# A change to a kernel

A Trainium2 kernel in raw Bass. Each change is traced through the code before it is run; then its result is given, and at the end why.

## The inputs

From the reference program:

~~~python
D_MODEL = 1024
BATCH = 1
SEQ = 256
DEPTH = 2
HEAD_DIM = 64
N_HEADS = D_MODEL // HEAD_DIM
N_KV_GROUPS = 2
HEADS_PER_GROUP = N_HEADS // N_KV_GROUPS
KV_DIM = N_KV_GROUPS * HEAD_DIM
CMP_BLOCK = 32
CMP_STRIDE = 16
CMP_HIDDEN = 256
SEL_BLOCK = 64
N_SELECT = 16
WINDOW = 512
Q_BLOCK = 128
SEL_FORCE = 100.0
ROPE_THETA = 10000.0
SCALE = HEAD_DIM ** -0.5
LRU_WIDTH = D_MODEL
LRU_HEADS = 16
LRU_BLOCK = LRU_WIDTH // LRU_HEADS
LRU_C = 8.0
CONV_WIDTH = 4
SSM_INNER = D_MODEL
SSM_HEAD_DIM = 64
SSM_HEADS = SSM_INNER // SSM_HEAD_DIM
SSM_GROUPS = 2
SSM_STATE = 128
SSM_CHUNK = 128
SSM_CONV_DIM = SSM_INNER + 2 * SSM_GROUPS * SSM_STATE
PEER_HEADS = 8
PEER_KEYS = 128
PEER_EXPERTS = PEER_KEYS * PEER_KEYS
PEER_QUERY_DIM = 256
PEER_HALF = PEER_QUERY_DIM // 2
PEER_TOPK = 16
PEER_CHUNK = 128
N_BRANCH = 3
IN_COLS = sum(IN_SIZES)
EPS = 1e-6
NEG = -1e30
kernel_name = 'hybrid_nsa_rglru_ssd_peer'
~~~

The reference program's inputs, by name, type and shape:

~~~text
x: float32 [1, 256, 1024]
positions: int32 [1, 256]
mix_norm_g: float32 [2, 1024]
w_in: float32 [2, 1024, 9536]
q_norm_g: float32 [2, 64]
k_norm_g: float32 [2, 64]
cmp_pe_k: float32 [2, 32, 64]
cmp_pe_v: float32 [2, 32, 64]
cmp_k_w1: float32 [2, 2048, 256]
cmp_k_w2: float32 [2, 256, 64]
cmp_v_w1: float32 [2, 2048, 256]
cmp_v_w2: float32 [2, 256, 64]
lru_conv_w: float32 [2, 4, 1024]
lru_conv_b: float32 [2, 1024]
lru_w_r: float32 [2, 16, 64, 64]
lru_b_r: float32 [2, 1024]
lru_w_i: float32 [2, 16, 64, 64]
lru_b_i: float32 [2, 1024]
lru_lambda: float32 [2, 1024]
ssm_conv_w: float32 [2, 4, 1536]
ssm_conv_b: float32 [2, 1536]
ssm_dt_bias: float32 [2, 16]
ssm_a_log: float32 [2, 16]
ssm_d: float32 [2, 16]
ssm_norm_g: float32 [2, 1024]
w_branch: float32 [2, 3, 1024, 1024]
w_out: float32 [2, 1024, 1024]
ffn_norm_g: float32 [2, 1024]
peer_w_q: float32 [2, 1024, 2048]
peer_sub_keys: float32 [2, 8, 2, 128, 128]
peer_u: float32 [2, 16384, 1024]
peer_v: float32 [2, 16384, 1024]
~~~

## The kernel

This version passes the check below. Parts that the changes do not touch are left out, as marked.

~~~python
from contextlib import ExitStack
import numpy as np
import concourse.bass as bass
from concourse import mybir
ALU = mybir.AluOpType
ACT = mybir.ActivationFunctionType
F32 = mybir.dt.float32
I32 = mybir.dt.int32
U32 = mybir.dt.uint32
F32R = mybir.dt.float32r
AX = mybir.AxisListType.X
P = 128
D = 1024
S = 256
L = 2
NT = S // P
KT = D // P
DH = 64
G = 2
NP = 8
NCMP = 15
CROWS = 31
EPS = 1e-6
SCALE = DH ** -0.5
NEG = -1e30
HALF = DH // 2
FX = 12
CONV = 4
PAD = CONV - 1
SH = 16
PH = 8
TOPK = 16
NKEY = 128
KV0, KV1, Q0, LX0, LG0, XBC0, Z0 = 0, 1, 2, 4, 6, 8, 11
W1K, W1V, MG0 = 13, 14, 15
BR0, OUT0, PQ0 = 21, 27, 29
GROUPS = 33
PIECES = 2 * GROUPS
WCOL = 2048
RING = 4
HIS = 3
UNSPLIT = range(2 * W1K, 2 * MG0)
SHARED = range(2 * BR0, 2 * BR0 + 11)
KV_COLS = 832
VC, VS, VW, GATE, DTC = 384, 512, 640, 768, 816
_vec = {}
_at = 0
for _name, _n in (("mix_g", 8), ("conv_w", 32), ("conv_b", 8), ("b_r", 8), ("b_i", 8), ("lam", 8),
                  ("xconv_w", 48), ("xconv_b", 12), ("ssm_g", 8), ("pe", 32)):
    _vec[_name] = (_at, _at + _n)
    _at += _n
VEC = _at
LRU_W = 2 * KT * P
W2 = 2 * 2 * DH
SMALL = VEC + LRU_W + W2
ROW_DTB, ROW_ALOG, ROW_D, ROW_QG, ROW_KG, ROWS = 0, 16, 32, 48, 112, 176
C_ID, C_UP, C_STRICT, C_CAUSAL, C_CMPB, C_CMPM, C_INV, C_IOTA, CONSTS = (
    0, 128, 256, 384, 640, 672, 704, 736, 864)
TWO_PI = 2 * np.pi
PI_A = 6.28125
PI_B = float(np.float32(np.float32(round((TWO_PI - PI_A) * 2 ** 21)) / 2 ** 21))
PI_C = float(TWO_PI - PI_A - PI_B)
ROUND = 1.5 * 2 ** 23
# ... lines 64 to 70 stand in the diff
    c = np.zeros((P, CONSTS), np.float32)
    k, j = np.arange(P)[:, None], np.arange(P)[None, :]
    c[:, C_ID:C_ID + P] = k == j
    c[:, C_UP:C_UP + P] = k <= j
    c[:, C_STRICT:C_STRICT + P] = k > j
    c[:, C_CAUSAL + P:C_CAUSAL + 2 * P] = np.where(j > k, NEG, 0)
    for t in range(NT):
        end = 16 * np.arange(NCMP)[None, :] + 31
        ok = end <= k + t * P
        c[:, C_CMPB + 16 * t:C_CMPB + 16 * t + NCMP] = np.where(ok, 0, NEG)
        c[:, C_CMPM + 16 * t:C_CMPM + 16 * t + NCMP] = ok
    c[:, C_INV:C_INV + HALF] = np.float32(10000.0) ** (-np.arange(HALF, dtype=np.float32) / HALF)
    c[:, C_IOTA:C_IOTA + NKEY] = np.arange(NKEY)
    return c
class Chain:
    def __init__(self, eng, sem):
        self.eng, self.sem, self.n = eng, sem, 0
    def add(self, ins):
        ins.then_inc(self.sem, 1)
        self.n += 1
    def settle(self):
        self.eng.wait_ge(self.sem, self.n)
    def link(self, ins):
        self.add(ins)
        self.settle()
def over(ap, n):
    return ap.unsqueeze(2).to_broadcast([ap.shape[0], ap.shape[1], n])
def times(ap, n):
    return ap.unsqueeze(1).to_broadcast([ap.shape[0], n, ap.shape[1]])
def trunk(nc, x_in, pos_tok, pos_row, const, wstream, small, rows, ffn_row, subkeys, xstream, out):
    V, A, PE, PO = nc.vector, nc.scalar, nc.tensor, nc.gpsimd
    with ExitStack() as ctx:
        def sb(name, shape, dt=F32, where=ctx):
            return where.enter_context(nc.sbuf_tensor(name, shape, dt))
        sems = {}
        def sem(name):
            sems[name] = ctx.enter_context(nc.semaphore(name))
            return sems[name]
        bank = [ctx.enter_context(nc.psum_tensor(f"bank{i}", [P, 512], F32)) for i in range(8)]
        cst = sb("cst", [P, CONSTS])
        ident = cst[:, C_ID:C_ID + P]
        upper = cst[:, C_UP:C_UP + P]
        strict = cst[:, C_STRICT:C_STRICT + P]
        x = sb("x", [P, NT, D])
        featH, featL = sb("featH", [P, KT, S], F32R), sb("featL", [P, KT, S], F32R)
        rope_c = sb("rope_c", [P, NT, DH])
        rope_s = sb("rope_s", [P, NT, DH])
        not_reset = sb("not_reset", [P, S])
        is_reset = sb("is_reset", [P, S])
        eps = sb("eps", [P, 1])
        st = sb("st", [P, 64])
        layer_at = nc.sbuf_base
        s_in = sem("inputs_loaded")
        s_setup = sem("setup")
        loaded = [sem(f"weights_loaded_{i}") for i in range(RING)]
        s_small = sem("small_loaded")
        s_rows = sem("rows_loaded")
        s_subk = sem("subkeys_loaded")
        s_dve, s_act, s_pool = sem("dve_chain"), sem("act_chain"), sem("pool_chain")
        s_hi, s_lo_pool, s_lo_dve = sem("weight_hi"), sem("weight_lo_pool"), sem("weight_lo_dve")
        s_proj, s_evac = sem("unit_multiplied"), sem("unit_taken")
        s_y0, s_y1 = sem("branch_hi"), sem("branch_split")
        s_ssq, s_nrm, s_nt, s_ntev = sem("norm_root"), sem("x_normed"), sem("x_turned"), sem("xT_taken")
        s_kr, s_krt = sem("k_squares"), sem("k_root")
        s_qr, s_qrt = sem("q_squares"), sem("q_root")
# ... lines 136 to 164 left out
        s_chosen, s_gt, s_gttk = sem("experts_chosen"), sem("choice_turned"), sem("choiceT_taken")
        s_xl = [sem(f"expert_weights_loaded_{i}") for i in range(XR)]
        s_xhi, s_xlo_pool, s_xlo_dve = sem("expert_weight_hi"), sem("expert_weight_lo_pool"), sem("expert_weight_lo_dve")
        s_xu, s_uev, s_gated = sem("expert_unit_multiplied"), sem("expert_gelu"), sem("expert_gated")
        s_hot, s_wp, s_wa = sem("one_hots"), sem("one_hots_weighted_pool"), sem("one_hots_weighted_act")
        s_gates = sem("gates_spread")
        s_gev_v, s_gev_a = sem("gates_taken_dve"), sem("gates_taken_act")
        s_phi, s_plo, s_xffn = sem("probs_hi"), sem("probs_lo"), sem("x_ffn")
        s_store = sem("stored")
        with ExitStack() as tmp:
            pt = sb("pt", [P, NT], I32, tmp)
            ptf = sb("ptf", [P, NT], F32, tmp)
            pr = sb("pr", [P, S], I32, tmp)
            prf = sb("prf", [P, S], F32, tmp)
            ang = sb("ang", [P, NT, HALF], F32, tmp)
            turn = sb("turn", [P, 2, NT, HALF], F32, tmp)
            arg = sb("arg", [P, 2, NT, HALF], F32, tmp)
            trig = sb("trig", [P, 2, NT, HALF], F32, tmp)
            with nc.Block(no_gpsimd_drain=True) as block:
                @block.sync
                def _(sp):
                    sp.dma_start(cst[:], const).then_inc(s_in, 16)
# ... lines 187 to 190 left out
                def _(dve):
# ... lines 192 to 198 left out
                    ch.link(V.tensor_tensor(ang[:], over(ptf[:], HALF),
                                            times(cst[:, C_INV:C_INV + HALF], NT), ALU.mult))
# ... lines 201 to 231 left out
        with nc.Fori(0, L) as layer:
# ... lines 233 to 257 left out
            def lo_count(u):
                return sum(on_pool(v) == on_pool(u) for v in range(u + 1) if v not in UNSPLIT)
# ... lines 260 to 270 left out
            def three_passes(o, s_hi_lo, m_hi_lo, first, last):
                PE.matmul(o, s_hi_lo[0], m_hi_lo[0], start=first, stop=False)
                PE.matmul(o, s_hi_lo[0], m_hi_lo[1], start=False, stop=False)
                return PE.matmul(o, s_hi_lo[1], m_hi_lo[0], start=False, stop=last)
# ... lines 275 to 294 left out
            with mix:
# ... lines 296 to 332 left out
                with nc.Block(no_gpsimd_drain=True) as block:
# ... lines 334 to 377 left out
                    def _(act):
# ... lines 379 to 383 left out
                        def take(u, dst, func=ACT.Copy, cols=256):
                            act.wait_ge(s_proj, u + 1)
                            A.activation(dst, bank[u % NB][:, 0:2 * cols].rearrange("p (f s) -> p f s", f=2),
# ... lines 387 to 411 left out
                        for n in range(4):
                            take(2 * LG0 + n, lgT[:, 2 * n:2 * n + 2, :], ACT.Gelu_apprx_tanh)
# ... lines 414 to 441 left out
                    def _(dve):
# ... lines 443 to 450 left out
                        for t in range(NT):
                            for h in range(2):
                                dve.wait_ge(s_nt, 2 * t + h + 1)
                                at = (slice(None), slice(4 * h, 4 * h + 4), slice(t * P, (t + 1) * P))
# ... lines 455 to 511 left out
                        def conv(dst, src, n, w, b, tiles):
                            for k in range(CONV):
                                for f in tiles:
                                    wk = w[:, k * n + f:k * n + f + 1]
                                    if k == 0:
                                        ins = V.tensor_scalar(dst[:, f, :], src[:, f, 0:S], wk, b[:, f:f + 1], ALU.mult, ALU.add)
                                    else:
                                        ins = V.scalar_tensor_tensor(dst[:, f, :], src[:, f, k:k + S], wk, dst[:, f, :],
# ... lines 520 to 549 left out
                with mid:
# ... lines 551 to 591 left out
                    with nc.Block(no_gpsimd_drain=True) as block:
# ... lines 593 to 597 left out
                        def _(pe):
# ... lines 599 to 618 left out
                            for u in UNSPLIT:
# ... lines 620 to 623 left out
                                for r in range(8):
# ... lines 625 to 627 left out
                                    mm = PE.matmul(o, pe_col[:, 16 * j + q:16 * j + q + 1].to_broadcast([P, CROWS]), w1[:, r, :],
# ... lines 629 to 802 left out
                        def _(act):
# ... lines 804 to 827 left out
                            A.activation(chid[:], bank[7][0:CROWS, :], ACT.Gelu_apprx_tanh).then_inc(s_chg, 1)
# ... lines 829 to 950 left out
                        def _(dve):
# ... lines 952 to 969 left out
                            def cmp_max(t):
# ... lines 971 to 974 left out
                                for g in range(G):
                                    V.scalar_tensor_tensor(pg[:, :, g, 0:NCMP],
                                                           bank[2 + g][:, 0:P].rearrange("p (i c) -> p i c", i=NP)[:, :, 0:NCMP],
                                                           SCALE, times(cst[:, C_CMPB + 16 * t:C_CMPB + 16 * t + NCMP], NP),
# ... lines 979 to 982 left out
                            def cmp_probs(t):
# ... lines 984 to 989 left out
                                V.tensor_tensor(pcv, pcv, times(cst[:, C_CMPM + 16 * t:C_CMPM + 16 * t + NCMP], 2 * NP),
                                                ALU.mult).then_inc(s_cp, 1)
                            def row_max(n):
# ... lines 993 to 997 left out
                                mask = cst[:, C_CAUSAL + P:C_CAUSAL + 2 * P] if t == 0 else cst[:, C_CAUSAL:C_CAUSAL + 2 * P]
# ... lines 999 to 1064 left out
                            def gated(c, g):
                                n = 2 * c + g
                                yh = yt.rearrange("p (h d) -> p h d", h=8)
                                dch.link(V.tensor_tensor(yh, xh[c][:, 8 * g:8 * g + 8, :],
                                                         over(row[:, ROW_D + 8 * g:ROW_D + 8 * g + 8], DH), ALU.mult))
                                dve.wait_ge(s_yd, 4 * c + 2 * g + 2)
                                V.tensor_tensor(yt, yt, bank[4 + g][:], ALU.add).then_inc(s_ydtk, 1)
                                dve.wait_ge(s_ydtk, n + 1)
                                if c:
                                    dve.wait_ge(s_yo, g + 1)
                                    dch.link(V.tensor_tensor(yt2.rearrange("p (h d) -> p h d", h=8),
                                                             bank[g][:].rearrange("p (h d) -> p h d", h=8),
                                                             over(ssd_e[:, 1, 8 * g:8 * g + 8], DH), ALU.mult))
                                    dch.link(V.tensor_tensor(yt, yt, yt2, ALU.add))
                                z = tok_z[:, c, g * 512:(g + 1) * 512]
                                V.tensor_tensor(z, z, yt, ALU.mult).then_inc(s_zy, 1)
                                dve.wait_ge(s_zy, n + 1)
# ... lines 1082 to 1094 left out
                            gated(0, 0)
                            gated(0, 1)
# ... lines 1097 to 1102 left out
                            gated(1, 0)
                            gate_branch(4)
                            gated(1, 1)
# ... lines 1106 to 1111 left out
                            for n in range(4):
                                t, h = n // 2, n % 2
                                at = (slice(None), slice(4 * h, 4 * h + 4), slice(t * P, (t + 1) * P))
# ... lines 1115 to 1127 left out
                with nc.Block(no_gpsimd_drain=True) as block:
# ... lines 1129 to 1145 left out
                    def _(dve):
                        for n in range(8, 12):
                            q = n % 4
                            dst, second, third = (mgT[:, 8 * b + 2 * q:8 * b + 2 * q + 2, :] for b in range(3))
                            dch.link(V.tensor_tensor(dst, dst, second, ALU.add))
# ... lines 1151 to 1154 left out
                            dch.link(V.tensor_tensor(dst, dst, third, ALU.add))
                            dch.link(V.tensor_copy(opH[:, 2 * q:2 * q + 2, :], dst))
                            dch.add(V.tensor_tensor(opL[:, 2 * q:2 * q + 2, :], dst,
# ... lines 1158 to 1168 left out
            late_at = layer_at + EXPERT_SMALL + 4 * EARLY * S
            key_at = layer_at + EXPERT_SMALL + 4 * NKEY * S - 4 * NT * 16 * P
            s_key = nc.alloc_sbuf_tensor_at("s_key", [P, NT, 16, P], F32, offset=key_at)
            xr_hi = nc.alloc_sbuf_tensor_at("xr_hi", [P, XR, D], F32R, offset=layer_at)
            xr = nc.alloc_sbuf_tensor_at("xr", [P, XR, D], F32, offset=layer_at + 4 * XR * D)
            xr_lo = nc.alloc_sbuf_tensor_at("xr_lo", [P, XR, D], F32R, offset=layer_at + 4 * XR * D)
            assert (PIECES - 4) % RING == 2 and 2 * XR * D == RING * WCOL
            def x_load(sp, m):
                if m >= XR:
                    sp.wait_ge(s_xu, m - XR + 1)
                else:
                    sp.wait_ge(s_proj, PIECES - 4 + m // 2 + 1)
                sp.dma_start(xr[:, m % XR], xstream[bass.ds(layer * (2 * NKEY) + m, 1)].rearrange("a p c -> (a p) c")
                             ).then_inc(s_xl[m % XR], 16)
            def x_hi(act, m):
                if m >= 2 * NKEY:
                    return
                act.wait_ge(s_xl[m % XR], 16 * (m // XR + 1))
                if m >= XR:
                    act.wait_ge(s_xu, m - XR + 1)
                A.activation(xr_hi[:, m % XR], xr[:, m % XR], ACT.Copy).then_inc(s_xhi, 1)
            def x_lo(eng, m):
                eng.wait_ge(s_xhi, m + 1)
                (PO if m < NKEY else V).tensor_tensor(
                    xr_lo[:, m % XR], xr[:, m % XR], xr_hi[:, m % XR].bitcast(F32), ALU.subtract
                ).then_inc(s_xlo_pool if m < NKEY else s_xlo_dve, 1)
            ffn = ExitStack()
            with ffn:
# ... lines 1197 to 1200 left out
                with ExitStack() as tmp:
                    qpT = sb("qpT", [P, 16, S], F32, tmp)
                    g_row = sb("g_row", [P, D], F32, tmp)
                    sq = sb("sq", [P, D], F32, tmp)
                    with nc.Block(no_gpsimd_drain=True) as block:
                        @block.sync
                        def _(sp):
# ... lines 1208 to 1213 left out
                            for m in range(XR):
                                x_load(sp, m)
                        @block.scalar
                        def _(act):
                            for t in range(NT):
                                ach.link(A.activation(sq[:], x[:, t, :], ACT.Square, accum_out=st[:, t:t + 1]))
                            A.activation(st[:, 2:4], st[:, 0:2], ACT.Sqrt, bias=eps[:], scale=1 / D).then_inc(s_hrt, 1)
                            for n in range(8):
                                act.wait_ge(s_proj, QU + n + 1)
                                A.activation(qpT[:, 2 * n:2 * n + 2, :],
                                             bank[(QU + n) % 4][:].rearrange("p (f s) -> p f s", f=2), ACT.Copy).then_inc(s_evac, 1)
                                split_hi(act, QU + n + HIS)
                            for n in range(8):
                                act.wait_ge(s_ps, n + 1)
                                A.activation(s_key[:, n // 4, 4 * (n % 4):4 * (n % 4) + 4, :],
                                             bank[4 + n % 2][:].rearrange("p (f s) -> p f s", f=4), ACT.Copy).then_inc(s_psev, 1)
                            act.wait_ge(s_proj, PIECES)
                            for m in range(XR - 1):
                                x_hi(act, m)
                            act.wait_ge(s_psev, 8)
                        @block.gpsimd
                        def _(pool):
                            for m in range(XR - 1):
                                x_lo(pool, m)
                        @block.vector
                        def _(dve):
                            dve.wait_ge(s_hrt, 1)
                            dve.wait_ge(s_hrow, 16)
                            dch.link(V.reciprocal(st[:, 4:6], st[:, 2:4]))
                            for t in range(NT):
                                V.scalar_tensor_tensor(h_tok[:, t, :], x[:, t, :], st[:, 4 + t:5 + t], g_row[:],
                                                       ALU.mult, ALU.mult).then_inc(s_hn, 1)
                            for n in range(4):
                                t, h = n // 2, n % 2
                                dve.wait_ge(s_ht, n + 1)
                                at = (slice(None), slice(4 * h, 4 * h + 4), slice(t * P, (t + 1) * P))
                                ht = bank[6 + h][:].rearrange("p (f s) -> p f s", f=4)
                                dch.link(V.tensor_copy(featH[at], ht))
                                V.tensor_tensor(featL[at], ht, featH[at].bitcast(F32), ALU.subtract).then_inc(s_htev, 1)
                            for n in range(8):
                                split_lo(dve, QU + n + HIS)
                        @block.tensor
                        def _(pe):
                            for n in range(4):
                                t, h = n // 2, n % 2
                                pe.wait_ge(s_hn, t + 1)
                                if n >= 2:
                                    pe.wait_ge(s_htev, n - 1)
                                for j in range(4):
                                    tr = PE.transpose(bank[6 + h][:, j * P:(j + 1) * P],
                                                      h_tok[:, t, (4 * h + j) * P:(4 * h + j + 1) * P], ident)
                                tr.then_inc(s_ht, 1)
                            pe.wait_ge(s_htev, 4)
                            for n in range(8):
                                if n >= 4:
                                    pe.wait_ge(s_evac, EV1 + n - 3)
                                feature_unit(pe, QU + n, feat, 4)
                            pe.wait_ge(s_subk, 16)
                            pe.wait_ge(s_evac, EV1 + 8)
                            for n in range(8):
                                t = n // 4
                                if n >= 2:
                                    pe.wait_ge(s_psev, n - 1)
                                for j in range(4):
                                    hx = 4 * (n % 4) + j
                                    mm = PE.matmul(bank[4 + n % 2][:, j * P:(j + 1) * P], qpT[:, hx, t * P:(t + 1) * P],
                                                   subk[:, hx, :], start=True, stop=True)
                                mm.then_inc(s_ps, 1)
            wide.close()
# ... lines 1283 to 1289 stand in the diff
                acts_at = nc.sbuf_base
                assert acts_at + 4 * EARLY * S == late_at
                acts = sb("acts", [P, NKEY, S], F32, tmp)
                QUARTER = NKEY // 4
                acts_lo = [nc.alloc_sbuf_tensor_at(f"acts_lo_{q}", [P, QUARTER, S], F32R, offset=acts_at + 4 * q * QUARTER * S)
                           for q in range(4)]
                free_at = [late_at]
                def early_sb(name, shape, dt=F32):
                    t = nc.alloc_sbuf_tensor_at(name, [P] + shape, dt, offset=free_at[0])
                    free_at[0] += 4 * int(np.prod(shape))
                    assert free_at[0] <= key_at
                    return t
                cand = early_sb("cand", [PH, 256])
                place = early_sb("place", [STEPS, 16])
                top_v, top_iu, top_i = early_sb("top_v", [16, TOPK]), early_sb("top_iu", [16, TOPK], U32), early_sb("top_i", [16, TOPK])
                cut = early_sb("cut", [256])
                best, pos = early_sb("best", [PH, TOPK]), early_sb("pos", [PH, TOPK], U32)
                part, partf = early_sb("part", [STEPS], U32), early_sb("partf", [STEPS])
# ... lines 1308 to 1332 stand in the diff
                    @block.sync
                    def _(sp):
                        for m in range(XR, 2 * NKEY):
                            x_load(sp, m)
                    @block.tensor
# ... lines 1338 to 1345 stand in the diff
                                mm = three_passes(b, [a[:, k, :] for a in w], [a[:, k, :] for a in feat],
                                                  k == 0, k == KT - 1)
# ... lines 1348 to 1354 stand in the diff
                                        tr = PE.transpose(bank[t][:, j * P:(j + 1) * P], sel[:, t, j, :], ident)
                                    tr.then_inc(s_gt, 1)
                        for g in range(GT):
# ... lines 1358 to 1372 stand in the diff
                        for i in range(NKEY):
                            pe.wait_ge(s_plo, i // 2 + 1)
                            pe.wait_ge(s_xlo_dve, i + 1)
                            m = VU + i
                            for t in range(NT):
                                ph = p_hi[:, pslot(i // 2), i % 2, t * P:(t + 1) * P]
                                pl = acts_lo[i // QUARTER][:, i % QUARTER, t * P:(t + 1) * P]
                                for p, w, first, last in ((ph, xr_hi, True, False), (ph, xr_lo, False, False), (pl, xr_hi, False, True)):
                                    for h in range(2):
                                        mm = PE.matmul(bank[2 * t + h][:], p, w[:, m % XR, h * 512:(h + 1) * 512],
                                                       start=first and i == 0, stop=last and i == NKEY - 1)
# ... lines 1384 to 1427 stand in the diff
                        for i in range(NKEY):
                            if i % 2 == 0:
                                p_hi_pair(i // 2 + 1)
# ... lines 1431 to 1447 stand in the diff
                            s = s_key[:, t, hx, :]
                            c = cut[:, 0:P]
                            dch.link(V.max(top_v[:, hx, 0:8], s))
                            dch.add(V.max_index(top_iu[:, hx, 0:8], top_v[:, hx, 0:8], s))
                            dch.link(V.match_replace(c, top_v[:, hx, 0:8], s, -3e38))
                            dch.link(V.max(top_v[:, hx, 8:16], c))
                            dch.add(V.max_index(top_iu[:, hx, 8:16], top_v[:, hx, 8:16], c))
                        def candidates():
                            dch.settle()
                            dch.add(V.tensor_copy(top_i[:], top_iu[:]))
                            tv = top_v[:].rearrange("p (h x) k -> p h x k", x=2)
                            for h in range(PH):
                                dch.add(V.tensor_tensor(cand[:, h, :].rearrange("p (a b) -> p a b", a=TOPK),
                                                        over(tv[:, h, 0, :], TOPK), times(tv[:, h, 1, :], TOPK), ALU.add))
                            dch.settle()
                        def pair_top(h):
                            s = cand[:, h, :]
                            dch.link(V.max(best[:, h, 0:8], s))
                            dch.add(V.max_index(pos[:, h, 0:8], best[:, h, 0:8], s))
                            dch.link(V.match_replace(cut[:], best[:, h, 0:8], s, -3e38))
                            dch.link(V.max(best[:, h, 8:16], cut[:]))
                            dch.add(V.max_index(pos[:, h, 8:16], best[:, h, 8:16], cut[:]))
                        def chosen(t):
                            dch.settle()
                            V.tensor_tensor(gate_rows(t), best[:], over(best[:, :, 0], TOPK), ALU.subtract).then_inc(s_cand, 1)
                            pf = pos[:].rearrange("p h k -> p (h k)")
                            ti = top_i[:].rearrange("p (h x) k -> p h x k", x=2)
                            for half in range(2):
                                dch.link(V.tensor_scalar(part[:], pf, (4, 15)[half], None,
                                                         (ALU.logical_shift_right, ALU.bitwise_and)[half]))
                                dch.link(V.tensor_copy(partf[:], part[:]))
                                dch.link(V.tensor_tensor(place[:], over(partf[:], 16), times(cst[:, C_IOTA:C_IOTA + 16], STEPS),
                                                         ALU.is_equal))
                                for h in range(PH):
                                    hh = place[:, h * TOPK:(h + 1) * TOPK, :]
# ... lines 1483 to 1488 stand in the diff
                            candidates()
                            for h in range(PH):
                                pair_top(h)
                            chosen(t)
                        dve.sem_inc(s_cand, 1)
                        for t in range(NT):
                            dve.wait_ge(s_gexp, t + 1)
                            dch.link(V.tensor_reduce(gs[:, t, 0, :], gate_rows(t), AX, ALU.add))
                            dch.link(V.reciprocal(gs[:, t, 1, :], gs[:, t, 0, :]))
                            dch.link(V.tensor_tensor(gate_rows(t), gate_rows(t), over(gs[:, t, 1, :], TOPK), ALU.mult))
                        dve.sem_inc(s_chosen, 1)
                        for t in range(NT):
                            dve.wait_ge(s_gt, t + 1)
# ... lines 1502 to 1539 stand in the diff
                                p_lo_pair(i // 2 + 1)
                            if i + XR - 1 < NKEY:
                                x_lo(dve, VU + i + XR - 1)
                        dve.wait_ge(s_xu, 2 * NKEY)
                        for t in range(NT):
                            for h in range(2):
                                xv = x[:, t, h * 512:(h + 1) * 512]
                                V.tensor_tensor(xv, xv, bank[2 * t + h][:], ALU.add).then_inc(s_xffn, 1)
                        dve.wait_ge(s_xffn, 4)
            clear()
        with nc.Block(no_gpsimd_drain=True) as block:
            @block.sync
            def _(sp):
                sp.dma_start(out.rearrange("(t p) d -> p t d", p=P), x[:]).then_inc(s_store, 16)
                sp.wait_ge(s_store, 16)
def _tiles(w):
    k, n = w.shape
    return w.reshape(k // P, P, n).transpose(1, 0, 2).reshape(P, -1)
def _vectors(v):
    return v.reshape(-1, P).T
def _layout(a):
    heads = [g * NP + i for i in range(NP) for g in range(G)]
    q_cols = np.concatenate([np.arange(h * DH, (h + 1) * DH) for h in heads])
    gate_cols = np.concatenate([np.arange(3 * h, 3 * h + 3) for h in heads])
    kv = 1024 + np.arange(768).reshape(6, 128)
    ag = 1792 + gate_cols
    lx, lg, z = 1840, 2864, 3888
    xbc, dt, mg = 4912, 6448, 6464
    stream = np.zeros((L, PIECES, P, WCOL), np.float32)
    small = np.zeros((L, P, SMALL), np.float32)
    rows = np.zeros((L, ROWS), np.float32)
    for l in range(L):
        w = a["w_in"][l]
        def put(g, cols):
            for h in range(2):
                c = cols[:, 256 * h:256 * (h + 1)]
                stream[l, 2 * g + h].reshape(P, KT, 256)[:, :, 0:c.shape[1]] = _tiles(c).reshape(P, KT, -1)
        put(KV0, w[:, np.concatenate([kv[0], kv[2], kv[4], kv[1]])])
        put(KV1, w[:, np.concatenate([kv[3], kv[5], ag, dt + np.arange(SH)])])
        for g in range(2):
            put(Q0 + g, w[:, q_cols[512 * g:512 * (g + 1)]])
            put(LX0 + g, w[:, lx + 512 * g:lx + 512 * (g + 1)])
            put(LG0 + g, w[:, lg + 512 * g:lg + 512 * (g + 1)])
            put(Z0 + g, w[:, z + 512 * g:z + 512 * (g + 1)])
            put(OUT0 + g, a["w_out"][l][:, 512 * g:512 * (g + 1)])
            stream[l, 2 * W1K + g] = _tiles(a["cmp_k_w1"][l][1024 * g:1024 * (g + 1)])
            stream[l, 2 * W1V + g] = _tiles(a["cmp_v_w1"][l][1024 * g:1024 * (g + 1)])
        for g in range(3):
            put(XBC0 + g, w[:, xbc + 512 * g:xbc + 512 * (g + 1)])
        for g in range(6):
            put(MG0 + g, w[:, mg + 512 * g:mg + 512 * (g + 1)])
            wb = a["w_branch"][l, g // 2]
            if g < 2:
                wb = wb[q_cols]
            put(BR0 + g, wb[:, 512 * (g % 2):512 * (g % 2 + 1)])
        for g in range(4):
            put(PQ0 + g, a["peer_w_q"][l][:, 512 * g:512 * (g + 1)])
        parts = {
            "mix_g": _vectors(a["mix_norm_g"][l]), "conv_w": _vectors(a["lru_conv_w"][l]),
            "conv_b": _vectors(a["lru_conv_b"][l]), "b_r": _vectors(a["lru_b_r"][l]),
            "b_i": _vectors(a["lru_b_i"][l]), "lam": _vectors(a["lru_lambda"][l]),
            "xconv_w": _vectors(a["ssm_conv_w"][l]), "xconv_b": _vectors(a["ssm_conv_b"][l]),
            "ssm_g": _vectors(a["ssm_norm_g"][l]),
            "pe": np.concatenate([_vectors(a["cmp_pe_k"][l]), _vectors(a["cmp_pe_v"][l])], 1),
        }
        for name, v in parts.items():
# ... lines 1606 to 1615 left out
    xs = np.empty((L, 2 * NKEY, P, D), np.float32)
    xs[:, :NKEY] = a["peer_u"].reshape(L, NKEY, NKEY, KT, P).transpose(0, 2, 4, 3, 1).reshape(L, NKEY, P, D)
    xs[:, NKEY:] = a["peer_v"].reshape(L, NKEY, NKEY, D).transpose(0, 2, 1, 3)
    return {
        "x": a["x"].reshape(S, D), "pos_tok": a["positions"].reshape(NT, P).T, "pos_row": a["positions"].reshape(S),
        "const": constants(), "wstream": stream.reshape(L * PIECES, P, WCOL), "small": small, "rows": rows,
        "ffn_row": a["ffn_norm_g"], "subkeys": sk, "xstream": xs.reshape(L * 2 * NKEY, P, D),
# ... lines 1623 to 1636 left out
~~~

## The check

Each version is built for the chip and then run in the instruction-level simulator with its race detector on. The run must end, and the outputs must be finite and agree with the reference within bounds. A version can fail by a data race, a semaphore race, a deadlock, NaN or inf, wrong values, a read of memory that it has not written, or a refusal by the build. The simulator fills memory that was never written with NaN and refuses most reads of bytes that still belong to an earlier tile.

## Change 1, to the kernel above

~~~diff
--- before.py
+++ after.py
@@ -64,7 +64,7 @@
 SIN_MAX = 3.1415925
 STEPS = PH * TOPK
 XR = 4
-EARLY = 44
+EARLY = 66
 GB = 4
 EXPERT_SMALL = 4 * (2 * XR * D + 2 * 512 + 2 * 2 * GB * P + 3 * S)
 def constants():
@@ -1283,7 +1283,7 @@
             with ExitStack() as tmp:
                 sb("expert_pieces", [P, 2 * XR * D], F32, tmp)
                 pair_at = nc.sbuf_base
-                gelu = sb("gelu", [P, 2, 2, S], F32, tmp)
+                sb("third_hot", [P, 2, 2, S], F32, tmp)
                 p_hi = nc.alloc_sbuf_tensor_at("p_hi", [P, 2, 2, S], F32R, offset=pair_at)
                 hot = sb("hot", [P, 2, 2, GB, P], F32, tmp)
                 choice = sb("choice", [P, 3, S], F32, tmp)
@@ -1308,25 +1308,31 @@
                 sel = early_sb("sel", [NT, 3, STEPS])
                 gs = early_sb("gs", [NT, 2, PH])
                 GT = S // GB
-                EVERY = 6
                 GBANKS = 3
-                UBANKS = 8 - GBANKS
-                HELD = 2 * UBANKS
+                IOTA_BANK = 3
+                UBANKS = 4
                 LAG = 3
                 VU = NKEY
+                LATE_PAIRS = (NKEY - EARLY) // 2
+                AFTER = 4
+                MIXED = NKEY - EARLY - AFTER
+                LATE_FROM = LATE_PAIRS - AFTER // 2
                 hot3 = nc.alloc_sbuf_tensor_at("hot3", [P, 2, GB, P], F32, offset=pair_at)
                 def hots(g):
                     return (hot[:, 0], hot[:, 1], hot3[:])[g % 3]
-                def held_after(g):
-                    return g // EVERY if g >= 0 and g % EVERY == EVERY - 1 and g // EVERY < HELD else None
+                def gelu_step(q):
+                    return 2 * q + 5
+                def spread_before(q):
+                    return gelu_step(q) - LAG + 1 if q < LATE_FROM else GT
+                def multiplied(g):
+                    return sum(spread_before(q) <= g for q in range(LATE_PAIRS))
                 def spread(g, c):
                     return (acts[:, c, GB * g:GB * (g + 1)],
                             bank[g % GBANKS][:].rearrange("p (s i) -> p i s", s=GB)[:, c, :])
-                LATE_PAIRS = (NKEY - EARLY) // 2
                 def pslot(r):
-                    return (r + LATE_PAIRS) % 2
+                    return r % 2
                 def ubank(m):
-                    return bank[GBANKS + (m // 2) % UBANKS]
+                    return bank[IOTA_BANK + 1 + (m // 2) % UBANKS]
                 def gate_rows(t):
                     return sel[:, t, 2, :].rearrange("p (h k) -> p h k", h=PH)
                 with nc.Block(no_gpsimd_drain=True) as block:
@@ -1338,8 +1344,11 @@
                     def _(pe):
                         def u_unit(m):
                             b = ubank(m)[:, (m % 2) * S:(m % 2 + 1) * S]
-                            if m >= HELD and m % 2 == 0:
-                                pe.wait_ge(s_uev, m // 2 - UBANKS + 1)
+                            r = m // 2 - UBANKS
+                            if r >= 0 and m % 2 == 0:
+                                pe.wait_ge(s_uev, r + 1)
+                                if r >= EARLY // 2:
+                                    pe.wait_ge(s_gated, r - EARLY // 2 + 1)
                             pe.wait_ge(s_xlo_pool, m + 1)
                             w = [a[:, m % XR].rearrange("p (k c) -> p k c", k=KT) for a in (xr_hi, xr_lo)]
                             for k in range(KT):
@@ -1348,7 +1357,7 @@
                             mm.then_inc(s_xu, 1)
                         for m in range(EARLY):
                             u_unit(m)
-                            if m == EARLY - 2:
+                            if m == EARLY - 5:
                                 pe.wait_ge(s_chosen, 1)
                                 for t in range(NT):
                                     for j in range(3):
@@ -1358,15 +1367,17 @@
                             if g >= GBANKS:
                                 pe.wait_ge(s_gev_a, g - GBANKS + 1)
                                 pe.wait_ge(s_gev_v, g - GBANKS + 1)
+                            else:
+                                pe.wait_ge(s_gttk, NT)
                             pe.wait_ge(s_wp, g + 1)
                             pe.wait_ge(s_wa, g + 1)
                             for j in range(GB):
                                 mm = PE.matmul(bank[g % GBANKS][:, j * P:(j + 1) * P], hots(g)[:, 0, j, :], hots(g)[:, 1, j, :],
                                                start=True, stop=True)
                             mm.then_inc(s_gates, 1)
-                            if held_after(g) is not None:
-                                u_unit(EARLY + held_after(g))
-                        for m in range(EARLY + HELD, NKEY):
+                            if g < MIXED:
+                                u_unit(EARLY + g)
+                        for m in range(EARLY + MIXED, NKEY):
                             u_unit(m)
                         pe.wait_ge(s_gev_v, GT)
                         pe.wait_ge(s_gev_a, GT)
@@ -1384,44 +1395,55 @@
                             mm.then_inc(s_xu, 1)
                     @block.scalar
                     def _(act):
-                        def activations(m, dst):
+                        def pair(m):
+                            return ubank(m)[:].rearrange("p (i s) -> p i s", i=2)
+                        def activations(m):
                             act.wait_ge(s_xu, m + 1)
-                            A.activation(dst, ubank(m)[:].rearrange("p (i s) -> p i s", i=2),
-                                         ACT.Gelu_apprx_tanh).then_inc(s_uev, 1)
+                            A.activation(acts[:, m - 1:m + 1, :], pair(m), ACT.Gelu_apprx_tanh).then_inc(s_uev, 1)
+                        def late_activations(q):
+                            m = EARLY + 2 * q + 1
+                            n = GB * spread_before(q)
+                            act.wait_ge(s_xu, m + 1)
+                            last = A.activation(pair(m)[:, :, 0:n], pair(m)[:, :, 0:n], ACT.Gelu_apprx_tanh)
+                            if n < S:
+                                last = A.activation(acts[:, m - 1:m + 1, n:S], pair(m)[:, :, n:S], ACT.Gelu_apprx_tanh)
+                            last.then_inc(s_uev, 1)
                         for m in range(EARLY):
-                            x_hi(act, m + XR - 1)
+                            if m + XR - 1 < EARLY:
+                                x_hi(act, m + XR - 1)
                             if m % 2:
-                                activations(m, acts[:, m - 1:m + 1, :])
-                            if m == EARLY - 3:
+                                activations(m)
+                            if m == EARLY - 7:
                                 act.wait_ge(s_cand, 2 + NT + 1)
                                 for t in range(NT):
                                     A.activation(gate_rows(t), gate_rows(t), ACT.Exp).then_inc(s_gexp, 1)
-                        act.wait_ge(s_gttk, NT)
                         for g in range(GT + LAG):
+                            if EARLY + g < NKEY:
+                                x_hi(act, EARLY + g)
+                            if g == 0:
+                                act.wait_ge(s_gttk, NT)
                             if g < GT:
                                 act.wait_ge(s_hot, g + 1)
                                 h1, s = hots(g)[:, 0, GB - 1, :], GB * g + GB - 1
                                 A.activation(h1, h1, ACT.Copy, scale=choice[:, 2, s:s + 1]).then_inc(s_wa, 1)
                             if g >= LAG:
-                                act.wait_ge(s_gev_v, g - LAG + 1)
-                                a, b = spread(g - LAG, slice(EARLY, NKEY))
+                                act.wait_ge(s_gates, g - LAG + 1)
+                                a, b = spread(g - LAG, slice(EARLY + 2 * multiplied(g - LAG), NKEY))
                                 A.activation(a, b, ACT.Copy).then_inc(s_gev_a, 1)
-                            if held_after(g + 1) is not None:
-                                x_hi(act, EARLY + held_after(g + 1) + XR - 1)
-                        for m in range(EARLY, NKEY):
-                            if m >= EARLY + HELD:
-                                x_hi(act, m + XR - 1)
-                            if m % 2:
-                                if m >= EARLY + 4:
-                                    act.wait_ge(s_gated, (m - EARLY) // 2 - 1)
-                                activations(m, gelu[:, (m - EARLY) // 2 % 2])
+                            for q in range(LATE_FROM):
+                                if gelu_step(q) == g:
+                                    late_activations(q)
                         def p_hi_pair(r):
                             if r < NKEY // 2:
                                 if r >= 2:
                                     act.wait_ge(s_xu, VU + 2 * (r - 2) + 2)
-                                else:
-                                    act.wait_ge(s_gated, LATE_PAIRS - 1 + r)
+                                if r == EARLY // 2:
+                                    act.wait_ge(s_gated, LATE_PAIRS)
                                 A.activation(p_hi[:, pslot(r)], acts[:, 2 * r:2 * r + 2, :], ACT.Copy).then_inc(s_phi, 1)
+                        x_hi(act, VU)
+                        for q in range(LATE_FROM, LATE_PAIRS):
+                            late_activations(q)
+                            x_hi(act, VU + q - LATE_FROM + 1)
                         act.wait_ge(s_gev_v, GT)
                         act.wait_ge(s_gev_a, GT)
                         p_hi_pair(0)
@@ -1431,17 +1453,16 @@
                             x_hi(act, VU + i + XR - 1)
                     @block.gpsimd
                     def _(pool):
-                        for m in range(XR - 1, EARLY + XR - 1):
+                        for m in range(XR - 1, EARLY):
                             x_lo(pool, m)
-                        pool.wait_ge(s_gttk, NT)
                         for g in range(GT):
+                            if EARLY + g < NKEY:
+                                x_lo(pool, EARLY + g)
+                            if g == 0:
+                                pool.wait_ge(s_gttk, NT)
                             pool.wait_ge(s_hot, g + 1)
                             h1, n = hots(g)[:, 0, 0:GB - 1, :], GB - 1
                             PO.tensor_tensor(h1, h1, over(choice[:, 2, GB * g:GB * g + n], P), ALU.mult).then_inc(s_wp, 1)
-                            if held_after(g) is not None:
-                                x_lo(pool, EARLY + held_after(g) + XR - 1)
-                        for m in range(EARLY + HELD + XR - 1, NKEY):
-                            x_lo(pool, m)
                     @block.vector
                     def _(dve):
                         def key_top(t, hx):
@@ -1483,6 +1504,8 @@
                                     dch.add(V.tensor_tensor(hh, hh, times(ti[:, h, half, :], TOPK), ALU.mult))
                                 dch.settle()
                                 dch.link(V.tensor_reduce(sel[:, t, half, :], place[:], AX, ALU.add))
+                        iota = bank[IOTA_BANK][:, 0:NKEY]
+                        dch.add(V.tensor_copy(iota, cst[:, C_IOTA:C_IOTA + NKEY]))
                         for t in range(NT):
                             for hx in range(16):
                                 key_top(t, hx)
@@ -1502,38 +1525,42 @@
                             V.tensor_copy(choice[:, :, t * P:(t + 1) * P],
                                           bank[t][:, 0:3 * P].rearrange("p (j s) -> p j s", j=3)).then_inc(s_gttk, 1)
                         dve.wait_ge(s_gttk, NT)
-                        def gated(r):
-                            dve.wait_ge(s_uev, EARLY // 2 + r + 1)
-                            a = acts[:, EARLY + 2 * r:EARLY + 2 * r + 2, :]
-                            V.tensor_tensor(a, a, gelu[:, r % 2], ALU.mult).then_inc(s_gated, 1)
+                        def gated(q):
+                            n = GB * spread_before(q)
+                            m = EARLY + 2 * q
+                            dve.wait_ge(s_uev, EARLY // 2 + q + 1)
+                            dve.wait_ge(s_gev_a, spread_before(q))
+                            a = acts[:, m:m + 2, 0:n]
+                            V.tensor_tensor(a, a, ubank(m)[:].rearrange("p (i s) -> p i s", i=2)[:, :, 0:n], ALU.mult
+                                            ).then_inc(s_gated, 1)
                         for g in range(GT + LAG):
-                            if g == LAG:
-                                dve.wait_ge(s_uev, EARLY // 2)
                             if g < GT:
                                 if g >= 3:
                                     dve.wait_ge(s_gates, g - 2)
-                                V.tensor_tensor(hots(g), cst[:, C_IOTA:C_IOTA + NKEY].unsqueeze(1).unsqueeze(1).to_broadcast([P, 2, GB, NKEY]),
+                                V.tensor_tensor(hots(g), iota.unsqueeze(1).unsqueeze(1).to_broadcast([P, 2, GB, NKEY]),
                                                 choice[:, 0:2, GB * g:GB * (g + 1)].unsqueeze(3).to_broadcast([P, 2, GB, NKEY]),
                                                 ALU.is_equal).then_inc(s_hot, 1)
                             if g >= LAG:
                                 dve.wait_ge(s_gates, g - LAG + 1)
-                                a, b = spread(g - LAG, slice(0, EARLY))
+                                dve.wait_ge(s_uev, EARLY // 2 + multiplied(g - LAG))
+                                a, b = spread(g - LAG, slice(0, EARLY + 2 * multiplied(g - LAG)))
                                 V.tensor_tensor(a, a, b, ALU.mult).then_inc(s_gev_v, 1)
+                            for q in range(LATE_FROM):
+                                if gelu_step(q) + 1 == g:
+                                    gated(q)
                         dve.wait_ge(s_gev_a, GT)
+                        dve.wait_ge(s_gev_v, GT)
                         def p_lo_pair(r):
                             if r < NKEY // 2:
                                 dve.wait_ge(s_phi, r + 1)
                                 i = 2 * r % QUARTER
                                 V.tensor_tensor(acts_lo[2 * r // QUARTER][:, i:i + 2, :], acts[:, 2 * r:2 * r + 2, :],
                                                 p_hi[:, pslot(r)].bitcast(F32), ALU.subtract).then_inc(s_plo, 1)
-                        for r in range(LATE_PAIRS - 1):
-                            gated(r)
-                        dve.wait_ge(s_gev_v, GT)
+                        x_lo(dve, VU)
+                        for q in range(LATE_FROM, LATE_PAIRS):
+                            gated(q)
+                            x_lo(dve, VU + q - LATE_FROM + 1)
                         p_lo_pair(0)
-                        for i in range(XR - 2):
-                            x_lo(dve, VU + i)
-                        gated(LATE_PAIRS - 1)
-                        x_lo(dve, VU + XR - 2)
                         dve.wait_ge(s_gated, LATE_PAIRS)
                         for i in range(NKEY):
                             if i % 2 == 0:
~~~

### Trace

1. Hunks in order.
 - `EARLY` 44 to 66: moves `late_at`, the acts split and the early tensors.
 - `gelu` becomes an unnamed `third_hot` of the same shape. `hot3` and `p_hi` still sit at `pair_at`.
 - Constants: `IOTA_BANK = 3`, `UBANKS = 4` (banks 4..7), `LATE_PAIRS = 31`, `MIXED = 58`, `LATE_FROM = 29`, plus `gelu_step`, `spread_before`, `multiplied`. `pslot` becomes r % 2.
 - PE: `u_unit` waits on `s_uev` and `s_gated`; the choice transposes come after unit 61; a `s_gttk` wait is added for g < 3; one u unit follows each gate step with g < `MIXED`.
 - ACT: late gelu in place in PSUM for tokens 0:n and into `acts` for n:S. The gate copy waits on `s_gates` where it waited on `s_gev_v`. `x_hi` is re-placed.
 - Pool: `x_lo` is re-placed.
 - DVE: iota is copied into bank 3, `gated` reads PSUM, the spread slice grows, and the tail is re-ordered.

2. Space. From `late_at` to `key_at` is 114688 - 67584 = 47104 bytes. The early tensors take 8192 + 8192 + 3072 + 1024 + 1024 + 1024 + 3072 + 128 = 25728. `third_hot` is 4096 bytes, as `gelu` was, so `acts_at + 4 * EARLY * S == late_at` keeps its form. Both asserts hold on the printed shapes.

3. Does each expert piece m still get one `x_hi` and one `x_lo`, in order? The earlier block does 0..2. ACT then does 3..65 in the unit loop, 66..127 at g = 0..61, then 128, 129, 130, and the closing loop goes on from 131. Pool does 3..65 and 66..127; DVE does 128..130 and on. The `s_xhi` count therefore equals m + 1 each time. `x_hi(127)` at g = 61 needs `s_xu` 124, that is unit 123, which PE runs after gate step 57. `x_hi(128)` needs unit 124, which PE runs after gate step 63, and ACT issues it only after its whole g loop.

4. Can the choice phase lock? PE stops after unit 61 for `s_chosen`. That needs the Exp, which ACT issues after `activations(59)`, needing `s_xu` 60. ACT's `x_hi(62)` before it needs `s_xu` 59. Both are met before PE stops. The `2 + NT + 1` of `s_cand` is unchanged; `chosen` and `sem_inc` give three, and any other increments stand in lines not shown. No lock is visible.

5. Mixed loop, first trips. g = 0: DVE hot 0, then ACT and Pool weighting, PE gates into bank 0, unit 66. Unit 66 waits `s_uev` 30, an early pair. Unit 74 (g = 8) has r = 33 and waits `s_uev` 34 and `s_gated` 1. Gelu q = 0 is at ACT g = 5 and needs `s_xu` 68, unit 67, which followed gates 1. `gated(0)` is at DVE g = 6. Both precede what gate step 8 needs.

6. Middle and last trips. In general unit 66+g (g even, at least 8) needs late pair q = g/2 - 4: gelu at step g-3, `gated` at step g-2. DVE's spread at step g waits `s_uev` 33 + `multiplied(g-3)`, whose last q has 2q+3 <= g-3, so its gelu stands at ACT step at most g-1. For q = 28 gelu is at g = 61 and `gated` at 62. For q = 29 and 30, n = 256 and both run after the loop; `gated` then needs `s_gev_a` 64, complete by then. No cycle appears.

7. Are the products right? For pair q, ACT copies gates for groups 0..2q+2, which is columns 0:4(2q+3) = 0:n. `gated(q)` multiplies those by the gelu left in PSUM after `dve.wait_ge(s_gev_a, spread_before(q))`. Columns n:S hold gelu, and DVE's spread multiplies groups from 2q+3 on after the matching `s_uev`. At g = 63 `multiplied` is 29, so ACT still copies units 124..127. Every element gets both factors once.

8. Does one `then_inc` cover the two late activations? Only `last` increments, and ScalarE's queue is strict FIFO by the Trainium skill's PSUM page. The two write different memory and neither reads the other's result. This leaves a small doubt about completion of the first, but no stated reordering.

9. Iota in bank 3. The DVE write is fp32, and `dch.add` is settled by the first `dch.link` in `key_top`. The hot compare has a single PSUM tensor input, with `choice` in SBUF, which is legal. PE writes bank 3 again at the value matmuls, after `s_gev_v` and `s_gev_a` reach 64; those follow the last `s_hot`. No other engine touches bank 3 between.

10. U banks 4..7. PE refills a bank after `s_uev` and, for late pairs, `s_gated`. ACT's in-place gelu follows `s_xu`, and DVE's read follows `s_uev`. The three engines take turns on each bank.

11. Gate banks 0..2. Who orders the two readers of `bank[g % GBANKS]`? DVE at step g does `dve.wait_ge(s_gates, g - LAG + 1)`, waits `s_uev`, and reads units 0:EARLY+2·multiplied. ACT now does `act.wait_ge(s_gates, g - LAG + 1)` and reads the remaining units of the same bank. The removed line was `act.wait_ge(s_gev_v, g - LAG + 1)`, which put ACT's read after DVE's. At g = 3 both wait for `s_gates` 1; DVE also needs `s_uev` 33, which ACT finished before its g loop. Both then read bank 0 over all 128 partitions.

12. Does another wait order that pair? `gated(q)` waits on `s_gev_a`, but it follows DVE's spread of step 2q+6 and covers groups only to 2q+2, while that spread reads group 2q+3. PE's waits on both `gev` counts order only its refill three groups later. ACT has no wait on `s_gev_v` until after the loop. So for each group the two reads have no order in either direction. The Trainium skill's PSUM page says ScalarE and VectorE may not be in one bank and quadrant at once, reads against reads and disjoint columns included; it raises `PSUM_COLLISION`.

13. Tail. `p_hi_pair(0)` follows both `gev` counts at 64, so `hot3` is free. Pair 33 waits `s_gated` 31. `p_lo_pair(0)` follows `s_gev_v` 64 and `s_phi` 1. Nothing is open here.

14. Weighing. Counts, products, space and lock-freedom all close. The one open place is step 11: ScalarE and VectorE read one gate bank with nothing between them, from the first gate group on. The forecast is a PSUM bank conflict. The remaining doubt is whether the checker flags two reads.

Verdict before the run: it fails with a data race (chance of passing: 37 in 100).

### Result

The version failed with a data race.

~~~text
PsumBankConflict: PSUM bank conflict (core 0): Activation READ(bank0) and the earlier DVE READ(bank0) both use PSUM bank 0, partitions 0-31, and nothing orders them: the earlier instruction is DVE instruction #748 and engine Activation is only synchronized with DVE instructions through #747.
Prior Instruction I-16129 : DVE TensorTensor wait:S[expert_gelu]>=33 out=[dt.float32@acts_set:[[32768, 128], [256, 66], [1, 4]]] in=[dt.float32@acts_set:[[32768, 128], [256, 66], [1, 4]], dt.float32@bank0_set:[[512, 128], [1, 66], [128, 4]]] op=AluOpType.mult  update:S[gates_taken_dve]++1
Current Instruction I-14214 : ACT Activation wait:S[gates_spread]>=1 out=[dt.float32@acts_set+16896:[[32768, 128], [256, 62], [1, 4]]] in=[dt.float32@bank0_set+66:[[512, 128], [1, 62], [128, 4]], 0, 1, 0] func=ActivationFunctionType.Copy  update:S[gates_taken_act]++1
~~~

## Trying a fix

Steps 11 and 12 already found this. DVE #748 is the spread of group 0 (`gates_taken_dve`, units 0 to 65); the Activation copy takes units 66 to 127 of bank 0 after `gates_spread` 1 only. The `act.wait_ge(s_gates, g - LAG + 1)` line must count `s_gev_v` again.

~~~diff
--- before.py
+++ after.py
@@ -1428,5 +1428,5 @@
                                 A.activation(h1, h1, ACT.Copy, scale=choice[:, 2, s:s + 1]).then_inc(s_wa, 1)
                             if g >= LAG:
-                                act.wait_ge(s_gates, g - LAG + 1)
+                                act.wait_ge(s_gev_v, g - LAG + 1)
                                 a, b = spread(g - LAG, slice(EARLY + 2 * multiplied(g - LAG), NKEY))
                                 A.activation(a, b, ACT.Copy).then_inc(s_gev_a, 1)
~~~

ACT's copy now follows DVE's read of the same group, which itself follows `s_gates`; PE refills after both. The new risk is a cycle: DVE's spread at step g needs late gelus from ACT step g-1 at most, and `gated(q)` at step 2q+6 needs ACT step 2q+5, so none closes. The in-place gelu in PSUM and the two late activations under one increment stay untested, since the first fault came earlier. They look sound, so passing is likely. Chance of passing: 85 in 100.

The patched version passed the check.

The patched version passed, which confirms the order and shows no cycle; it was not run on a chip. The patch cures the fault and gives up only the freedom of ACT's gate copy from DVE's multiply on the same group. "must count `s_gev_v` again" is too strong: a wait of DVE's multiply on `s_gev_a` would also order the pair, though no run tried it. The other hunks passed together, none alone.

## Why change 1 failed

The deciding rule is in the message and in the Trainium skill's PSUM page: two engines must not use one bank and quadrant together, two reads and disjoint columns included. Before the change, `act.wait_ge(s_gev_v, g - LAG + 1)` protected these lines. By that page a run on a chip could be wrong too, since nothing keeps the two reads apart in time: overlapping ScalarE and VectorE reads raise `PSUM_COLLISION` and mostly return wrong data.

The trace in hindsight. Steps 11 and 12 decided it and hold: the first found the swapped wait, the second ruled out `s_gev_a` and PE's refill waits as a substitute. Neither mentions ACT's wait for `s_hot`, which orders DVE only up to the one-hots issued before the multiply. The message settles step 14's doubt: two reads are flagged. The patched version keeps the pair of activations under one `then_inc`, so the small doubt of step 8 was not a failure in that run. Its pass also bears out the space, count and lock checks of steps 2 to 7 in the simulator, with the wait on `s_gev_v` present. Step 4's count of `s_cand` rests partly on lines left out, as the step itself says.

To carry over. When a wait on another reader's completion is swapped for a wait on the producer, check whether both readers are ScalarE and VectorE on one PSUM bank and quadrant: they need an order even for reads of disjoint columns.
